# A change to a kernel

A Trainium2 kernel in raw Bass. Each change is traced through the code before it is run; then its result is given, and at the end why.

## The inputs

From the reference program:

~~~python
D_MODEL = 1024
BATCH = 1
SEQ = 128
DEPTH = 1
DEC_BATCH = 1
DEC_SEQ = 2048
PAST_LEN = 128
GRID_W = 64
D_MIX = D_MODEL
D_RNN = D_MIX // 2
D_HY = D_MIX - D_RNN
N_RNN_HEADS = 8
RNN_HEAD_DIM = D_RNN // N_RNN_HEADS
RG_CONV_W = 4
RG_C = 8.0
HY_CONV_W = 3
HY_ORDER = 2
HY_BANDS = 16
HY_EMB = 1 + 2 * HY_BANDS
HY_FH = 64
HY_DECAY_TARGET = 1e-2
HY_DECAY_PCT_SHORT = 0.3
HY_DECAY_PCT_LONG = 1.5
D_FF = ((8 * D_MODEL // 3 + 127) // 128) * 128
FFN_CONV_W = 3
D_IN = 2 * D_RNN + 3 * D_HY
N_MOD = 6
EPS = 1e-6
kernel_name = 'hymba_rglru_hyena_prefix_dit_step'
~~~

The reference program's inputs, by name, type and shape:

~~~text
x_prompt: float32 [1, 128, 1024]
x_sample: float32 [1, 2048, 1024]
state_rglru: float32 [1, 1, 2, 512]
c: float32 [1, 1024]
c_ctx: float32 [1024]
w_ada: float32 [1, 1024, 6144]
b_ada: float32 [1, 6144]
g_norm1: float32 [1, 1024]
g_norm2: float32 [1, 1024]
w_in: float32 [1, 1024, 2560]
rg_conv_w: float32 [1, 4, 512]
rg_conv_b: float32 [1, 512]
rg_gate_w: float32 [1, 2, 2, 8, 64, 64]
rg_gate_b: float32 [1, 2, 2, 512]
rg_a: float32 [1, 2, 512]
hy_conv_w: float32 [1, 3, 1536]
hy_conv_b: float32 [1, 1536]
hf_w1: float32 [1, 33, 64]
hf_b1: float32 [1, 64]
hf_w2: float32 [1, 64, 64]
hf_b2: float32 [1, 64]
hf_w3: float32 [1, 64, 2048]
hf_freq: float32 [1, 2, 64]
hy_bias: float32 [1, 2, 512]
g_rnn_out: float32 [1, 512]
g_hy_out: float32 [1, 512]
w_out: float32 [1, 1024, 1024]
w_up: float32 [1, 1024, 5632]
ffn_conv_w: float32 [1, 3, 3, 2816]
ffn_conv_b: float32 [1, 2816]
w_down: float32 [1, 2816, 1024]
g_final: float32 [1024]
~~~

## The kernel

This version passes the check below. Parts that the changes do not touch are left out, as marked.

~~~python
import math
from contextlib import ExitStack
import numpy as np
import concourse.bass as bass
from concourse import mybir
from concourse.alu_op_type import AluOpType as ALU
F32 = mybir.dt.float32
F32R = mybir.dt.float32r
ACT = mybir.ActivationFunctionType
P = 128
D_MODEL = 1024
KM = D_MODEL // P
SEQ_LAT, SEQ_CTX = 2048, 128
T = SEQ_LAT + SEQ_CTX
GRID_W = 64
GRID_H = SEQ_LAT // GRID_W
D_RNN = D_HY = 512
CT = D_RNN // P
D_FF = 2816
KF = D_FF // P
HY_BANDS = 16
HY_EMB = 1 + 2 * HY_BANDS
HY_FH = 64
N_MOD = 6
EPS = 1e-6
RG_C = 8.0
N_CONV = 4 * CT
N_IN = 5 * CT
TILE_BLOCKS = [(0, 4), (4, 4), (8, 4), (12, 3), (15, 2)]
TOKEN_BLOCKS = [(first * P, count * P) for first, count in TILE_BLOCKS]
NB = len(TOKEN_BLOCKS)
CTX_AT = SEQ_LAT
TT = T // P
POS_LAT, POS_CTX = 2 * SEQ_LAT, 2 * SEQ_CTX
POS = POS_LAT + POS_CTX
POS_HALF = POS // 2
POS_BLOCKS = [(s, min(512, POS_HALF - s)) for s in range(0, POS_HALF, 512)]
ROW_TILES = POS // P
PARAMS = {}
for _name, _width in (("g1", KM), ("g2", KM), ("go", KM), ("cw", 4 * N_CONV), ("cb", N_CONV),
                      ("gate_b", 4 * CT), ("rg_a", 2 * CT), ("h0", 2 * CT), ("hy_b", 2 * CT),
                      ("ffn_w", 9 * KF), ("ffn_b", KF), ("mlp_b", 2), ("mlp_f", 2),
                      ("ada_b", N_MOD * KM)):
    PARAMS[_name] = (sum(w for _, w in PARAMS.values()), _width)
N_PARAMS = sum(w for _, w in PARAMS.values())
SHIFT1, SCALE1, GATE1, SHIFT2, SCALE2, GATE2 = (KM * j for j in range(N_MOD))
LAT, CTX = 0, 1
FILLED = {"mlp": 3, "constants": 5, "act_c": 6, "hyena": 10}
ADA_EARLY = 2 * D_MODEL
LATE_TILES = N_MOD * KM - ADA_EARLY // P
LATE_PER_TURN = LATE_TILES // (2 * CT)
COND_COLS = 32
UNITS = ([(kind, n) for ct in range(CT) for kind, n in (("x", ct), ("y", ct), ("h", 2 * ct), ("h", 2 * ct + 1))]
# ... lines 54 to 61 stand in the diff
    def done(self, instruction):
        self.n += 1
        instruction.then_inc(self.sem, 1)
    def wait(self):
        self.engine.wait_ge(self.sem, self.start + self.n)
def segments(start, width):
    cut = min(max(CTX_AT, start), start + width)
    return [(s, w, m) for s, w, m in ((start, cut - start, LAT), (cut, start + width - cut, CTX)) if w]
def weight_buffers(sb, sem, zero, tag):
    return {
        "zero": zero[:].unsqueeze(2).broadcast_to([P, KM, P]),
        "whole": sb(tag + "_w_whole", [P, KM, P], F32),
        "hi": sb(tag + "_w_hi", [P, 2, KM, P], F32R),
        "lo": sb(tag + "_w_lo", [P, 2, KM, P], F32R),
        "loaded": sem(f"{tag}_w_loaded"),
        "hi_ready": sem(f"{tag}_w_hi_ready"),
        "ready": sem(f"{tag}_w_ready"),
        "block_done": sem(f"{tag}_block_done"),
    }
def weight_split(nc, pool, wb, n, u, first=False, free=None):
    pool.wait_ge(wb["loaded"], n * 16 + 16)
    if not first:
        pool.wait_ge(wb["block_done"], (n - 1) * NB if free is None else free)
    nc.gpsimd.tensor_tensor(wb["hi"][:, u], wb["whole"][:], wb["zero"], ALU.add).then_inc(wb["hi_ready"], 1)
    pool.wait_ge(wb["hi_ready"], n + 1)
    nc.gpsimd.tensor_tensor(wb["lo"][:, u], wb["whole"][:], wb["hi"][:, u].bitcast(F32),
                            ALU.subtract).then_inc(wb["ready"], 1)
ADA_CHUNKS, MLP_SLOTS = ADA_EARLY // 512, 4
HOME_AFTER = 4 * CT + 2
LAST_PARTS = [(2, [(0, 1000, 0)]), (4, [(1000, 1880, 1000)]),
              (5, [(1880, SEQ_LAT, 1880), (CTX_AT, T, PAD_AT_CTX - PAD_AT_LAT)])]
def by_position(t):
    return t.rearrange("p (t n) -> p t n", n=P)
def of_half(t, h, apart):
    if apart:
        return t[:, h * SEQ_LAT // 2:(h + 1) * SEQ_LAT // 2].rearrange("p (a b) -> p a b", b=32)
    return t[:, :SEQ_LAT].rearrange("p (a h b) -> p h a b", h=2, b=32)[:, h]
def in_proj(nc, sem, d, keep):
    with ExitStack() as ctx:
        def sb(name, shape, dt=F32):
            return ctx.enter_context(nc.sbuf_tensor(name, shape, dt))
        def psum(name, shape, dt=F32):
            return ctx.enter_context(nc.psum_tensor(name, shape, dt))
        xh_first, xl_first = (sb(q + "_first", [P, DIRECT, KM, P], F32R) for q in ("xh", "xl"))
        padded = sb("padded", [P, PAD_LEN])
        result = sb("in_result", [P, T])
        shared, x = keep["home"][:, :3 * T], keep["home"][:, 3 * T:]
        gate_w = sb("gate_w", [P, 4, P])
        gate_i = sb("rg_gate_i", [P, 2, 512])
        states = sb("rg_states", [P, CT, 2])
        columns_x = sb("in_columns", [P, TT])
        cond = sb("cond", [P, KM, 2])
        work = sb("softplus_work", [P, 6, 2 * CT])
        bf = sb("mlp_bf", [P, 2])
        sb("in_gap", [P, 16])
        wb = weight_buffers(sb, sem, keep["zero"], "in")
        with ExitStack() as lent:
            def borrowed(name, shape):
                return lent.enter_context(nc.sbuf_tensor(name, shape, F32))
            wada = borrowed("wada", [P, ADA_CHUNKS, KM, 512])
            ada_rows = borrowed("ada_rows_early", [P, 2, 512])[:, 0]
            feats, hidden = borrowed("feats", [P, POS_HALF]), borrowed("hidden", [P, POS_HALF])
            angle, turns = borrowed("angle", [P, MLP_SLOTS, 512]), borrowed("turns", [P, MLP_SLOTS, 512])
            w1, w2 = borrowed("mlp_w1", [P, P]), borrowed("mlp_w2", [P, P])
        xh_rest, xl_rest = (sb(q + "_rest", [P, TT - DIRECT, KM, P], F32R) for q in ("xh", "xl"))
        norm_banks, banks = psum("in_norm_banks", [P, 3, 512]), psum("in_banks", [P, NB, 512])
        ada_sums, ada_turned = banks[:, 4], norm_banks[:, 2, 0:ADA_EARLY // P * 2]
        def row(t):
            slot = t % 8
            return shared[:, slot * D_MODEL:(slot + 1) * D_MODEL] if slot < 6 else x[:, (slot - 6) * D_MODEL:(slot - 5) * D_MODEL]
        junk = result[:, T - D_MODEL:]
        def values(n):
            b, slot = n // KM, n % 4
            if slot < 2:
                return gate_i[:, slot]
            at, width = TOKEN_BLOCKS[b]
            if b == NB - 1:
# ... lines 139 to 144 stand in the diff
                return first[:, start:start + count, k]
            return rest[:, start - DIRECT:start - DIRECT + count, k]
        def by_tile(bank, b):
            return bank[:, :TILE_BLOCKS[b][1] * P].rearrange("p (t n) -> p t n", n=P)
        forward_h, decay, backward_h = (shared[:, j * T:(j + 1) * T] for j in range(3))
        gated_x = backward_h
        bank_free, result_ready, result_stored, x_ready, tap_done = (sem(q) for q in (
            "in_bank_free", "in_result_ready", "in_result_stored", "rg_x_ready", "in_tap_done"))
        gate_w_cleared, padded_cleared = sem("gate_w_cleared"), sem("padded_cleared")
        gate_w_loaded, y_loaded, mixed_stored, states_stored = (sem("rg_" + q) for q in (
            "gate_w_loaded", "y_loaded", "mixed_stored", "states_stored"))
        gate_mm, gate_done, decay_done, root_done, gated, x_gated = (sem("rg_" + q) for q in (
            "gate_mm", "gate_done", "decay_done", "root_done", "gated", "x_gated"))
        weighed, input_ready, scanned, state_done, summed, out_ready = (sem("rg_" + q) for q in (
            "weighed", "input_ready", "scanned", "state_done", "summed", "out_ready"))
        params, ident, mod, act_c = (keep[q] for q in ("params", "ident", "mod", "act_c"))
        shift, scale = mod[:, SHIFT1:SHIFT1 + KM, :], keep["scale1"]
        loaded, mlp_loaded, feats_loaded, hidden_stored = (sem(q) for q in (
            "mod_loaded", "mlp_loaded", "feats_loaded", "hidden_stored"))
        wada_loaded = [sem(f"ada_loaded{c}") for c in range(ADA_CHUNKS)]
        row_loaded = [sem(f"row_loaded{u}") for u in range(8)]
        filled, act_done, dve_step, bf_ready, pick_ready = (keep["filled"], sem("silu_and_exp_done"), sem("mod_dve_step"),
                                                            sem("mlp_bf_ready"), sem("pick_ready"))
        chunk_done, chunk_copied, chunk_turned, chunk_added, scale_ready = (sem("ada_" + q) for q in (
            "chunk_done", "chunk_copied", "chunk_turned", "chunk_added", "scale_ready"))
        mlp_mm, angle_ready, scaled, counted, turns_done, reduced, sine_done = (sem("mlp_" + q) for q in (
            "mm", "angle_ready", "scaled", "counted", "turns_done", "reduced", "sine_done"))
        squared, mean_ready, root_ready, rstd_ready, row_scaled, turned, value_ready, hi_ready, lo_ready = (
            sem("norm_" + q) for q in ("squared", "mean_ready", "root_ready", "rstd_ready", "row_scaled", "turned",
                                       "value_ready", "hi_ready", "lo_ready"))
        home_loaded = sem("hy_home_loaded")
        part_ready, parts_stored = sem("last_part_ready"), sem("last_part_stored")
        b0, f0 = PARAMS["mlp_b"][0], PARAMS["mlp_f"][0]
        npos, lag = len(POS_BLOCKS), 3
        flat = [(layer, b - lag * layer) for b in range(npos + lag) for layer in range(2) if 0 <= b - lag * layer < npos]
        two_pi_hi = 6.28125
        two_pi_lo = 2 * math.pi - two_pi_hi
        round_magic = 1.5 * 2.0 ** 23
        pi_below = 3.1415925
        cw0, cb0 = PARAMS["cw"][0], PARAMS["cb"][0]
        gb0, h00 = PARAMS["gate_b"][0], PARAMS["h0"][0]
        gates_of = {4 * ct + 2 * direction + 1: (ct, direction) for ct in range(CT) for direction in range(2)}
        def stores_before(n):
            return sum(kind != "x" for kind, _ in UNITS[:n])
        def x_before(n):
            return sum(kind == "x" for kind, _ in UNITS[:n])
        def pre_slot(kind, n):
            return n if kind == "h" else 3 * CT + n
        def gate_number(ct, direction, gate, b):
            return ((2 * ct + direction) * 2 + gate) * NB + b
        with nc.Block() as block:
            @block.sync
            def _(sp):
                def load_weights(n):
                    sp.dma_start(wb["whole"][:], d["w_in"][n]).then_inc(wb["loaded"], 16)
                def load_gate_weights(ct):
                    for half in range(2):
                        q = slice(64 * half, 64 * half + 64)
                        sp.dma_start(gate_w[q, :, q], d["gate_w"][ct][half]).then_inc(gate_w_loaded, 16)
# ... lines 204 to 217 left out
                for half in range(2):
                    at = half * HY_FH
                    to, of = slice(at, at + HY_FH), slice(half * POS_HALF, half * POS_HALF + POS_HALF)
                    sp.dma_start(w1[at:at + HY_EMB, to], d["mlp_w1"]).then_inc(mlp_loaded, 16)
                    sp.dma_start(w2[to, to], d["mlp_w2"]).then_inc(mlp_loaded, 16)
                    sp.dma_start(feats[at:at + HY_EMB], d["feats"][:, of]).then_inc(feats_loaded, 16)
# ... lines 224 to 238 left out
                sp.wait_ge(sine_done, 2 * npos)
# ... lines 240 to 284 left out
            def _(act):
                def evict(n):
                    kind, _ = UNITS[n]
                    if kind == "y":
                        if stores_before(n):
                            act.wait_ge(result_stored, 16 * stores_before(n))
                        for b, (s, w) in enumerate(TOKEN_BLOCKS):
                            act.wait_ge(wb["block_done"], n * NB + b + 1)
                            nc.scalar.activation(result[:, s:s + w], banks[:, b, :w],
                                                 ACT.Gelu_apprx_tanh).then_inc(bank_free, 1)
                        act.wait_ge(bank_free, n * NB + NB)
                        act.sem_inc(result_ready, 1)
                        return
                    if stores_before(n):
                        act.wait_ge(result_ready, stores_before(n))
                    if x_before(n):
                        act.wait_ge(x_ready, x_before(n))
                    for b, (s, w) in enumerate(TOKEN_BLOCKS):
                        act.wait_ge(wb["block_done"], n * NB + b + 1)
                        for at, width, m in segments(s, w):
                            to = at + (PAD_AT_LAT if m == LAT else PAD_AT_CTX - CTX_AT)
                            last = nc.scalar.activation(padded[:, to:to + width], banks[:, b, at - s:at - s + width],
                                                        ACT.Copy)
                        last.then_inc(bank_free, 1)
                def gates(ct, direction):
                    job = 2 * ct + direction
                    root = (forward_h, backward_h)[direction]
                    if direction:
                        act.wait_ge(input_ready, job)
                    elif ct:
                        act.wait_ge(mixed_stored, 16 * ct)
                    for gate in range(2):
                        at = gb0 + (2 * direction + gate) * CT + ct
                        for b, (s, w) in enumerate(TOKEN_BLOCKS):
                            n = gate_number(ct, direction, gate, b)
                            act.wait_ge(gate_mm, n + 1)
                            if gate == 0:
                                to = root[:, s:s + w]
                            elif direction == 0:
                                to = gated_x[:, s:s + w]
                            else:
                                to = gate_i[:, b % 2, :w]
                                if ct * NB + b >= 2:
                                    act.wait_ge(x_gated, ct * NB + b - (b >= 2) * 1 if b >= 2 else ct * NB)
                            nc.scalar.activation(to, norm_banks[:, n % 3, :w], ACT.Sigmoid,
                                                 bias=params[:, at:at + 1]).then_inc(gate_done, 1)
                    at = direction * CT + ct
                    act.wait_ge(gate_done, gate_number(ct, direction, 1, 0))
                    if job:
                        act.wait_ge(scanned, 2 * job)
                    nc.scalar.activation(decay, root, ACT.Exp, scale=keep["nsp8"][:, at:at + 1]).then_inc(decay_done, 1)
                    act.wait_ge(decay_done, 2 * job + 1)
                    nc.scalar.activation(root, root, ACT.Tanh, scale=keep["sp4"][:, at:at + 1]).then_inc(decay_done, 1)
                    act.wait_ge(decay_done, 2 * job + 2)
                    nc.scalar.activation(root, root, ACT.Sqrt).then_inc(root_done, 1)
                def scale_angle(n):
                    layer, b = flat[n]
                    w = POS_BLOCKS[b][1]
# ... lines 343 to 349 stand in the diff
                    layer, b = flat[n]
                    s, w = POS_BLOCKS[b]
                    act.wait_ge(angle_ready, n + 1)
                    nc.scalar.activation((hidden if layer else feats)[:, s:s + w], angle[:, n % MLP_SLOTS, :w],
                                         ACT.Sin).then_inc(sine_done, 1)
                def copy_chunk(c):
                    act.wait_ge(chunk_done, c + 1)
                    if c:
                        act.wait_ge(chunk_turned, c)
                    nc.scalar.activation(ada_rows, ada_sums, ACT.Copy).then_inc(chunk_copied, 1)
                def square(t):
                    act.wait_ge(row_loaded[t % 8], 16 * (t // 8 + 1))
                    if t:
                        act.wait_ge(squared, t)
                    nc.scalar.activation(junk, row(t), ACT.Square, accum_out=columns_x[:, t:t + 1]).then_inc(squared, 1)
                def root(b):
                    first, count = TILE_BLOCKS[b]
                    act.wait_ge(mean_ready, b + 1)
                    nc.scalar.activation(columns_x[:, first:first + count], columns_x[:, first:first + count],
                                         ACT.Sqrt).then_inc(root_ready, 1)
                def scale_last(b):
                    t = sum(TILE_BLOCKS[b]) - 1
                    act.wait_ge(rstd_ready, b + 1)
                    nc.scalar.activation(row(t), row(t), ACT.Copy, scale=columns_x[:, t:t + 1]).then_inc(row_scaled, 1)
                def high(b, k):
                    n = KM * b + k
                    act.wait_ge(value_ready, n + 1)
                    nc.scalar.activation(in_block(xh_first, xh_rest, b, k), by_tile(values(n), b),
                                         ACT.Copy).then_inc(hi_ready, 1)
                def evict_first(i):
                    u, b = FIRST_UNITS[i]
                    s, w = TOKEN_BLOCKS[b]
                    bank = banks[:, i % NB]
                    act.wait_ge(wb["block_done"], i + 1)
                    if u:
                        nc.scalar.activation(result[:, s:s + w], bank[:, :w], ACT.Copy).then_inc(bank_free, 1)
                        return
                    for at, width, m in segments(s, w):
                        to = at + (PAD_AT_LAT if m == LAT else PAD_AT_CTX - CTX_AT)
                        last = nc.scalar.activation(padded[:, to:to + width], bank[:, at - s:at - s + width], ACT.Copy)
                    last.then_inc(bank_free, 1)
                act.wait_ge(loaded, 48)
                act.wait_ge(filled, FILLED["act_c"])
                nc.scalar.activation(act_c[:, :, 0:2], cond[:], ACT.Silu).then_inc(act_done, 1)
                act.wait_ge(dve_step, 1)
                nc.scalar.activation(work[:, 1, :], work[:, 0, :], ACT.Exp).then_inc(act_done, 1)
                act.wait_ge(bf_ready, 1)
                for n in range(8):
                    if n >= 4:
                        sine(n - 4)
                    scale_angle(n)
                    if n in (4, 6):
                        copy_chunk((4, 6).index(n))
                for t in range(sum(TILE_BLOCKS[0])):
                    square(t)
                copy_chunk(2)
                sine(4)
                root(0)
                scale_last(0)
                copy_chunk(3)
                for b in range(NB):
                    if b == 2:
                        act.wait_ge(hidden_stored, 32)
                        act.wait_ge(padded_cleared, 1)
                    for k in range(KM):
                        high(b, k)
                        if b == 0 and k in (1, 3):
                            sine(5 + k // 2)
                            scale_angle(8 + k // 2)
# ... lines 419 to 425 stand in the diff
                        if b and k == 4 and b + 1 < NB:
                            root(b + 1)
                            scale_last(b + 1)
                    if b == 0:
                        sine(9)
# ... lines 431 to 437 stand in the diff
                gates(*gates_of[1])
                for n in range(2, N_IN):
                    evict(n)
                    if n in gates_of:
                        gates(*gates_of[n])
            @block.vector
            def _(dve):
                own = Steps(dve, tap_done)
                def convolve_last(n):
                    kind, tile = UNITS[n]
                    dve.wait_ge(result_stored, 16 * stores_before(n))
                    for part, (evicted, spans) in enumerate(LAST_PARTS):
                        dve.wait_ge(bank_free, n * NB + evicted)
                        for tap in range(1, 4):
                            at_w = cw0 + (CT + tile) * 4 + tap
                            weight = params[:, at_w:at_w + 1]
                            for lo, hi, at in spans:
                                source, out = padded[:, at + tap:at + tap + hi - lo], result[:, lo:hi]
                                if tap == 1:
                                    last = nc.vector.tensor_scalar(out, source, weight,
                                                                   params[:, cb0 + CT + tile:cb0 + CT + tile + 1],
                                                                   ALU.mult, ALU.add)
                                else:
                                    last = nc.vector.scalar_tensor_tensor(out=out, in0=source, scalar=weight, in1=out,
                                                                          op0=ALU.mult, op1=ALU.add)
                            if tap < 3:
                                own.done(last)
                                own.wait()
                            elif part < len(LAST_PARTS) - 1:
                                last.then_inc(part_ready, 1)
                            else:
                                last.then_inc(result_ready, 1)
                def convolve(n):
                    kind, tile = UNITS[n]
                    channel, first_tap, y = (tile, 0, x) if kind == "x" else (CT + tile, 1, result)
                    dve.wait_ge(bank_free, n * NB + NB if n else FIRST_UNITS.index((0, NB - 1)) + 1)
                    if kind == "x":
                        if tile:
                            dve.wait_ge(out_ready, tile)
                    elif stores_before(n):
                        dve.wait_ge(result_stored, 16 * stores_before(n))
                    for tap in range(first_tap, 4):
                        at_w = cw0 + channel * 4 + tap
                        weight = params[:, at_w:at_w + 1]
                        spans = [(padded[:, at + tap:at + tap + width], y[:, to:to + width]) for to, at, width in (
                            (0, 0, SEQ_LAT), (CTX_AT, PAD_AT_CTX - PAD_AT_LAT, SEQ_CTX))]
                        if kind == "h" and tile < CT:
                            spans[:1] = [(of_half(padded[:, tap:], h, False), of_half(y, h, True)) for h in range(2)]
                        for source, out in spans:
                            if tap == first_tap:
                                last = nc.vector.tensor_scalar(out, source, weight,
                                                               params[:, cb0 + channel:cb0 + channel + 1],
                                                               ALU.mult, ALU.add)
                            else:
                                last = nc.vector.scalar_tensor_tensor(out=out, in0=source, scalar=weight, in1=out,
                                                                      op0=ALU.mult, op1=ALU.add)
                        if tap < 3:
                            own.done(last)
# ... lines 496 to 564 left out
                def slot(t, n):
                    return t[:, n % MLP_SLOTS, :POS_BLOCKS[flat[n][1]][1]]
                def count_turns(n):
                    dve.wait_ge(scaled, n + 1)
                    nc.vector.tensor_scalar(slot(turns, n), slot(angle, n), 1 / (2 * math.pi), round_magic,
                                            ALU.mult, ALU.add).then_inc(counted, 1)
                def subtract_turns(n):
                    value, k = slot(angle, n), slot(turns, n)
                    dve.wait_ge(turns_done, n + 1)
                    for step, part in enumerate((two_pi_hi, two_pi_lo)):
                        nc.vector.scalar_tensor_tensor(out=value, in0=k, scalar=-part, in1=value,
                                                       op0=ALU.mult, op1=ALU.add).then_inc(reduced, 1)
                        dve.wait_ge(reduced, 2 * n + step + 1)
# ... lines 578 to 656 left out
                        scale_rows(1)
                for n in range(N_IN):
                    if n == N_IN - 1:
                        convolve_last(n)
                    elif UNITS[n][0] != "y":
                        convolve(n)
                    if n in gates_of:
                        scan(*gates_of[n])
            @block.gpsimd
            def _(pool):
                def gate_x(ct, direction):
                    if direction == 0:
                        pool.wait_ge(gate_done, gate_number(ct, 1, 0, 0))
                        nc.gpsimd.tensor_tensor(gated_x, gated_x, x[:], ALU.mult).then_inc(gated, 1)
                        return
                    pool.wait_ge(gated, ct + 1)
                    for b, (s, w) in enumerate(TOKEN_BLOCKS):
                        pool.wait_ge(gate_done, gate_number(ct, 1, 1, b) + 1)
                        nc.gpsimd.tensor_tensor(x[:, s:s + w], x[:, s:s + w], gate_i[:, b % 2, :w],
                                                ALU.mult).then_inc(x_gated, 1)
                for cleared in (w1, w2, feats):
                    nc.gpsimd.memset(cleared[:], 0.0).then_inc(filled, 1)
                nc.gpsimd.memset(keep["ones"][:], 1.0).then_inc(filled, 1)
                nc.gpsimd.memset(keep["zero"][:], 0.0).then_inc(filled, 1)
                nc.gpsimd.memset(act_c[:], 0.0).then_inc(filled, 1)
                nc.gpsimd.memset(gate_w[:], 0.0).then_inc(gate_w_cleared, 1)
                nc.gpsimd.memset(padded[:], 0.0).then_inc(padded_cleared, 1)
                pool.wait_ge(filled, FILLED["act_c"])
                for n, (layer, b) in enumerate(flat):
                    pool.wait_ge(counted, n + 1)
                    count = turns[:, n % MLP_SLOTS, :POS_BLOCKS[b][1]]
                    nc.gpsimd.tensor_scalar(count, count, -round_magic, None, ALU.add).then_inc(turns_done, 1)
                    if n in (5, 7):
                        weight_split(nc, pool, wb, n // 7, n // 7, first=True)
                for n in range(2, N_IN):
                    weight_split(nc, pool, wb, n, n % 2, free=FIRST_UNITS.index((0, NB - 1)) + 1 if n == 2 else None)
                    if n - 2 in gates_of:
                        gate_x(*gates_of[n - 2])
                pool.wait_ge(mixed_stored, 16 * CT)
                pool.wait_ge(hidden_stored, 32)
                upper, lower = by_position(keep["hidden"][HY_FH:]), by_position(keep["hidden"][:HY_FH])
                pool.wait_ge(wb["ready"], N_IN)
                for n, part in enumerate((upper[:, :33, :HY_FH], upper[:, 32, HY_FH:], lower[:, :32, HY_FH:], lower[:, 33])):
                    nc.gpsimd.memset(part, 0.0).then_inc(filled, 1)
                    pool.wait_ge(filled, FILLED["act_c"] + n + 1)
            @block.tensor
            def _(pe):
                def chunk(c):
                    pe.wait_ge(wada_loaded[c], 16)
                    if c:
                        pe.wait_ge(chunk_copied, c)
                    for k in range(KM):
                        group = k % 4
                        q = slice(COND_COLS * group, COND_COLS * group + COND_COLS)
                        last = pe.matmul(ada_sums[q], act_c[:, k], wada[:, c, k], start=(k < 4), stop=(k >= 4))
                    last.then_inc(chunk_done, 1)
                def mlp(n):
                    layer, b = flat[n]
# ... lines 715 to 723 stand in the diff
                    if c:
                        pe.wait_ge(chunk_added, c)
                    else:
                        pe.wait_ge(pick_ready, 4)
                    for j in range(4):
                        last = pe.matmul(ada_turned[:, 8 * c + 2 * j:8 * c + 2 * j + 2], ada_rows[:, j * P:j * P + P],
                                         keep["pick"][:], start=True, stop=True)
                    last.then_inc(chunk_turned, 1)
                def turn(b, k):
                    n = KM * b + k
                    first, count = TILE_BLOCKS[b]
                    pe.wait_ge(row_scaled, first + count)
                    if n == 2:
                        pe.wait_ge(chunk_added, ADA_CHUNKS)
                    if n >= 3:
                        pe.wait_ge(value_ready, n - 2)
                    for t in range(count):
                        last = pe.transpose(norm_banks[:, n % 3, t * P:t * P + P], row(first + t)[:, k * P:k * P + P], ident[:])
                    last.then_inc(turned, 1)
                def product(out, b, u, parts=range(KM)):
                    pieces = [(wb["hi"], xh_first, xh_rest), (wb["hi"], xl_first, xl_rest), (wb["lo"], xh_first, xh_rest)]
                    for k in parts:
                        for j, (weight, first, rest) in enumerate(pieces):
                            last = pe.matmul(by_tile(out, b), weight[:, u, k], in_block(first, rest, b, k),
                                             start=(k == 0 and j == 0), stop=(k == KM - 1 and j == 2))
                    if k == KM - 1:
                        last.then_inc(wb["block_done"], 1)
                def first_product(i, k):
# ... lines 752 to 759 stand in the diff
                            pe.wait_ge(bank_free, i - NB + 1)
                    pe.wait_ge(lo_ready, KM * b + k + 1)
                    product(banks[:, i % NB], b, u, [k])
                def unit(n):
                    pe.wait_ge(wb["ready"], n + 1)
                    for b in range(NB):
                        if n == 2 and b == 3:
                            gate_products(*gates_of[1])
                        pe.wait_ge(bank_free, (n - 1) * NB + b + 1)
                        product(banks[:, b], b, n % 2)
                def gate_products(ct, direction):
                    pe.wait_ge(x_ready, ct + 1)
                    pe.wait_ge(gate_w_loaded, 32 * (ct + 1))
                    for gate in range(2):
                        for b, (s, w) in enumerate(TOKEN_BLOCKS):
                            n = gate_number(ct, direction, gate, b)
                            if n >= 3:
                                pe.wait_ge(gate_done, n - 2)
                            pe.matmul(norm_banks[:, n % 3, :w], gate_w[:, 2 * direction + gate, :], x[:, s:s + w],
                                      start=True, stop=True).then_inc(gate_mm, 1)
                pe.wait_ge(mlp_loaded, 64)
                pe.wait_ge(feats_loaded, 32)
                pe.wait_ge(act_done, 1)
                for n in range(8):
                    mlp(n)
                    if n in (3, 5, 7):
                        chunk((3, 5, 7).index(n))
                    if n in (4, 6):
                        turn_chunk((4, 6).index(n))
                turn_chunk(2)
                chunk(3)
                turn(0, 0)
                turn(0, 1)
                turn_chunk(3)
                for b in range(NB):
                    todo = [(i, k) for i in FIRST_WINDOWS[b] for k in range(KM)]
                    for k in range(2 if b == 0 else 0, KM):
# ... lines 797 to 805 stand in the diff
                    for k in range(KM):
                        first_product(i, k)
                for n in range(2, N_IN):
                    if n > 2 and n - 1 in gates_of:
                        gate_products(*gates_of[n - 1])
                    unit(n)
def interleave(*lists):
    keyed = [((i + 0.5) / len(x), n, i) for n, x in enumerate(lists) for i in range(len(x))]
    return [lists[n][i] for _, n, i in sorted(keyed)]
def moved(stages, *names):
    out = []
    for stage, j in stages:
        out.append((stage, j))
        if stage in names:
            out.append((stage + "_send", j))
            if j >= 2:
                out.append((stage + "_fetch", j - 2))
            if j == 7:
                out += [(stage + "_fetch", 6), (stage + "_fetch", 7)]
    return out
def one_ahead(producer, consumer):
    return [(producer, 0)] + [x for j in range(8) for x in ((producer, j + 1), (consumer, j)) if x[1] < 8]
def numbered(stage, *which):
    return [(stage, j) for j in which]
CONV_FIRST = (numbered("turn_rows", 0, 1) + numbered("first", 0, 1) + numbered("turn_rows", 2) + numbered("first", 2, 3)
              + numbered("turn_rows", 3) + numbered("first", 4, 5, 6, 7))
CONV_MIDDLE = (numbered("second", 0, 1, 2, 3) + [x for j in range(4) for x in (("back1", j), ("second", j + 4))]
               + numbered("back1", 4, 5, 6, 7))
CONV_LAST = (numbered("turn_pairs", 0, 1, 2, 3) + numbered("back2", 0) + numbered("turn_pairs", 4, 5) + numbered("back2", 1)
             + numbered("turn_pairs", 6, 7) + numbered("back2", 2, 3))
FILTER_FIRST, FILTER_SECOND = one_ahead("taps", "f_first"), numbered("f_second", *range(8))
CONV_CHAIN = CONV_FIRST + CONV_MIDDLE + CONV_LAST
FILTER_CHAIN = FILTER_FIRST + FILTER_SECOND
BATCHES = {"turn_rows": 4, "first": 8, "second": 8, "back1": 8, "turn_pairs": 8, "back2": 4, "taps": 8, "f_first": 8, "f_second": 8,
           "ctx_turn": 1, "ctx_forward": 1, "ctx_back": 1, "ctx_taps": 1, "ctx_filter": 1,
           "ada": LATE_PER_TURN, "ada_turn": LATE_PER_TURN}
def ada(j):
    return [("ada", j), ("ada_turn", j)]
MOVED = ("first", "f_first")
TAPS_IN_FIRST, IN_GAP = 2, 14
CTX_FORWARD = [("ctx_turn", 0), ("ctx_taps", 0), ("ctx_forward", 0)]
SEND_FIRST = moved([("bulk_first", 0)] + CONV_FIRST, *MOVED)
SEND_FIRST_AND_TAPS = moved([("bulk_first", 0)] + CONV_FIRST[:2] + FILTER_FIRST[:1] + CONV_FIRST[2:5] + FILTER_FIRST[1:2]
                            + CONV_FIRST[5:], *MOVED)
FILTER_ONCE = moved(interleave(FILTER_FIRST, [("ctx_taps", 0)]) + [("load_second", 0)], *MOVED)
WITH_FILTER = (CONV_MIDDLE[:2] + FILTER_FIRST[IN_GAP:IN_GAP + 1] + CONV_MIDDLE[2:3] + FILTER_FIRST[IN_GAP + 1:]
               + CONV_MIDDLE[3:4] + interleave(CONV_MIDDLE[4:], ada(1) + ada(2)))
LAST_HALF = ([("bulk_last", 0)] + interleave(CONV_LAST, FILTER_SECOND[:6], ada(3) + [("ctx_back", 0)])
             + interleave(FILTER_SECOND[6:], [("ctx_filter", 0)]))
def from_taps(n):
    return moved(interleave(FILTER_FIRST[n:IN_GAP], CTX_FORWARD + ada(0)) + WITH_FILTER + LAST_HALF, *MOVED)
FIRST_TURN, BOTH = from_taps(0), SEND_FIRST_AND_TAPS + from_taps(TAPS_IN_FIRST)
ONLY_CONV = moved([("ctx_turn", 0), ("ctx_forward", 0)] + ada(0) + ada(1) + CONV_MIDDLE + ada(2)
                  + interleave(CONV_LAST, ada(3) + [("ctx_back", 0)]), *MOVED)
SLOT_ROWS = [j % 2 * 4 + j // 2 for j in range(8)]
def across(rows):
    return rows.rearrange("(k s) i c -> (s i) k c", s=4)
def eighths(t, j, apart):
    order = "p (h a b) -> p h a b" if apart else "p (a h b) -> p h a b"
    return t[:, :SEQ_LAT].rearrange(order, h=2, b=32)[:, :, :, 8 * j:8 * j + 8]
def hyena(nc, sem, d, keep, finished):
    with ExitStack() as ctx:
        def sb(name, shape, dt=F32):
            return ctx.enter_context(nc.sbuf_tensor(name, shape, dt))
# ... lines 870 to 1317 left out
def down_memory(nc):
    with ExitStack() as ctx:
        def sb(name, shape, dt=F32):
            return ctx.enter_context(nc.sbuf_tensor(name, shape, dt))
# ... lines 1322 to 1337 left out
    before = DOWN_GROUPS[g - 1]
# ... lines 1339 to 1348 left out
def ffn_down(nc, sem, d, keep, memory, up):
    column, gate, gain, h, hh, hl, gated = (memory[q] for q in ("column", "gate", "gain", "h", "hh", "hl", "gated"))
    banks = up["banks"]
# ... lines 1352 to 1369 left out
    def bank(i, half):
        return banks[:, 2 * (3 - i % 4) + half]
# ... lines 1372 to 1386 left out
    def spare(i):
        pair = 3 - (3 * (i // 3) + 2) % 4
        return banks.rearrange("p (s n) c -> p s (n c)", n=2)[:, pair]
# ... lines 1390 to 1602 left out
def out_and_up(nc, sem, d, keep, finished, down_sem):
    pitch = GRID_W + 2
    memory = down_memory(nc)
    with ExitStack() as ctx:
        def sb(name, shape, dt=F32):
            return ctx.enter_context(nc.sbuf_tensor(name, shape, dt))
# ... lines 1609 to 1617 left out
        banks = ctx.enter_context(nc.psum_tensor("out_up_banks", [P, 8, 512], F32))
        wb = weight_buffers(sb, sem, keep["zero"], "up")
        with ExitStack() as lent:
            def borrowed(name, shape, dt=F32):
                return lent.enter_context(nc.sbuf_tensor(name, shape, dt))
# ... lines 1623 to 1636 left out
        acc, turned_banks, sums = banks[:, 0:5], banks[:, 5:7], banks[:, 7, 0:2]
        factor_bank, gate_bank = banks[:, 0:5], banks[:, 5:7]
# ... lines 1639 to 1647 left out
        x_squared, x_mean, x_root, x_rstd, x_scaled, x_turned = (sem("up_x_" + q) for q in (
            "squared", "mean", "root", "rstd", "scaled", "turned"))
# ... lines 1650 to 1679 left out
        down = ffn_down(nc, down_sem, d, keep, memory, {
            "banks": banks, "h": h[:], "lo_ready": lo_ready, "x_stored": x_stored, "h_ready": h_ready, "h_stored": h_stored,
            "block_done": wb["block_done"], "gate_out": gate_out, "factor_free": factor_free,
            "gate_rows_stored": gate_rows_stored})
        with nc.Block() as block:
# ... lines 1685 to 1770 left out
            def _(act):
# ... lines 1772 to 1807 left out
                def lower(t):
# ... lines 1809 to 1814 left out
                    for k in range(KM // 2):
                        last = nc.scalar.activation(xn[:, slot, k], turned_banks[:, 0, k * P:k * P + P], ACT.Identity,
# ... lines 1817 to 2183 left out
def filter_tables():
# ... lines 2185 to 2187 left out
    feats, decay = np.zeros((HY_EMB, POS), f32), np.zeros((CT, P, ROW_TILES, P), f32)
    m = np.arange(P)
    for rt in range(ROW_TILES):
# ... lines 2191 to 2197 left out
        angle = omega[:, None] * bands[None, :]
        feats[:, rt * P:rt * P + P] = np.concatenate([t[:, None], np.cos(angle), np.sin(angle)], 1).T
# ... lines 2200 to 2202 left out
    return feats, decay
# ... lines 2204 to 2242 left out
def layout(x_prompt, x_sample, state_rglru, c, c_ctx, w_ada, b_ada, g_norm1, g_norm2, w_in, rg_conv_w, rg_conv_b,
# ... lines 2244 to 2261 left out
    feats, decay = filter_tables()
    up = units(w_up[0])
    arrays = {
# ... lines 2265 to 2276 left out
        "ident": np.eye(P, dtype=f32), "feats": feats, "decay": decay,
# ... lines 2278 to 2299 left out
~~~

## The check

Each version is built for the chip and then run in the instruction-level simulator with its race detector on. The run must end, and the outputs must be finite and agree with the reference within bounds. A version can fail by a data race, a semaphore race, a deadlock, NaN or inf, wrong values, a read of memory that it has not written, or a refusal by the build. The simulator fills memory that was never written with NaN and refuses most reads of bytes that still belong to an earlier tile.

## Change 1, to the kernel above

~~~diff
--- before.py
+++ after.py
@@ -54,8 +54,10 @@
          + [("h", n) for n in range(2 * CT, 3 * CT)])
 PAD_AT_LAT, PAD_AT_CTX = 2, 2 + SEQ_LAT + 3
 PAD_LEN = PAD_AT_CTX + SEQ_CTX + 1
-FIRST_UNITS = [(0, 0), (0, 1), (1, 0), (0, 2), (1, 1), (0, 3), (1, 2), (0, 4), (1, 3), (1, 4)]
-FIRST_WINDOWS = [[], [0], [1, 2], [3, 4], [5, 6]]
+FIRST_UNITS = [(0, 0), (1, 0), (0, 1), (1, 1), (0, 2), (1, 2), (0, 3), (1, 3), (0, 4), (1, 4)]
+FIRST_WINDOWS = [[0], [1], [2, 3], [4, 5], [6, 7]]
+FIRST_EVICTIONS = [[], [0], [1], [2], [3, 4]]
+MLP_BANKS = 4
 class Steps:
     def __init__(self, engine, sem, start=0):
         self.engine, self.sem, self.start, self.n = engine, sem, start, 0
@@ -139,6 +141,8 @@
                 first = PAD_AT_LAT + 1536 + (slot - 2) * width
                 return padded[:, first:first + width]
             return padded[:, PAD_AT_LAT + 1536:PAD_AT_LAT + 2048] if slot == 2 else result[:, 512:1024]
+        def mlp_bank(n):
+            return banks[:, MLP_BANKS - 1 - n % MLP_BANKS]
         def in_block(first, rest, b, k):
             start, count = TILE_BLOCKS[b]
             if start < DIRECT:
@@ -343,7 +347,7 @@
                     act.wait_ge(mlp_mm, n + 1)
                     if n >= MLP_SLOTS:
                         act.wait_ge(sine_done, n - MLP_SLOTS + 1)
-                    nc.scalar.activation(angle[:, n % MLP_SLOTS, :w], banks[:, n % 4, :w], ACT.Identity,
+                    nc.scalar.activation(angle[:, n % MLP_SLOTS, :w], mlp_bank(n)[:, :w], ACT.Identity,
                                          bias=bf[:, layer:layer + 1],
                                          scale=params[:, f0 + layer:f0 + layer + 1]).then_inc(scaled, 1)
                 def sine(n):
@@ -419,7 +423,7 @@
                         if b == 0 and k in (5, 6):
                             sine(7 + k - 5)
                         if k == 5 and b:
-                            for i in FIRST_WINDOWS[b - 1]:
+                            for i in FIRST_EVICTIONS[b]:
                                 evict_first(i)
                         if b + 1 < NB and k < TILE_BLOCKS[b + 1][1]:
                             square(TILE_BLOCKS[b + 1][0] + k)
@@ -431,7 +435,7 @@
                         root(1)
                         scale_last(1)
                 act.wait_ge(lo_ready, KM * NB)
-                for i in range(FIRST_WINDOWS[NB - 1][0], 2 * NB):
+                for i in range(FIRST_EVICTIONS[NB - 1][-1] + 1, 2 * NB):
                     evict_first(i)
                 act.wait_ge(bank_free, 2 * NB)
                 nc.scalar.activation(result[:], result[:], ACT.Gelu_apprx_tanh).then_inc(result_ready, 1)
@@ -715,9 +719,9 @@
                     s, w = POS_BLOCKS[b]
                     if layer == 1:
                         pe.wait_ge(sine_done, flat.index((0, b)) + 1)
-                    if n >= 4:
-                        pe.wait_ge(scaled, n - 3)
-                    pe.matmul(banks[:, n % 4, :w], (w2 if layer else w1)[:], feats[:, s:s + w],
+                    if n >= MLP_BANKS:
+                        pe.wait_ge(scaled, n - MLP_BANKS + 1)
+                    pe.matmul(mlp_bank(n)[:, :w], (w2 if layer else w1)[:], feats[:, s:s + w],
                               start=True, stop=True).then_inc(mlp_mm, 1)
                 def turn_chunk(c):
                     pe.wait_ge(chunk_copied, c + 1)
@@ -752,8 +756,8 @@
                     u, b = FIRST_UNITS[i]
                     if k == 0:
                         pe.wait_ge(wb["ready"], u + 1)
-                        if i < 4:
-                            pe.wait_ge(sine_done, 2 * npos)
+                        if i < MLP_BANKS:
+                            pe.wait_ge(scaled, max(n for n in range(2 * npos) if MLP_BANKS - 1 - n % MLP_BANKS == i) + 1)
                         if i == 4:
                             pe.wait_ge(chunk_copied, ADA_CHUNKS)
                         if i >= NB:
@@ -797,9 +801,8 @@
                         turn(b, k)
                         if b == 0 and k in (2, 5):
                             mlp(8 + k // 5)
-                        for step in todo[:1]:
-                            first_product(*step)
-                        todo = todo[1:]
+                        if b:
+                            first_product(*todo.pop(0))
                     for step in todo:
                         first_product(*step)
                 for i in range(FIRST_WINDOWS[NB - 1][-1] + 1, 2 * NB):
~~~

### Trace

1. Hunks in order.
- `FIRST_UNITS` now alternates units per block. `FIRST_WINDOWS` becomes `[[0],[1],[2,3],[4,5],[6,7]]`, and `FIRST_EVICTIONS` and `MLP_BANKS = 4` are new.
- `mlp_bank(n)` maps MLP step n to PSUM bank 3 - n%4.
- `scale_angle` reads that bank.
- ACT evicts `FIRST_EVICTIONS[b]` at k == 5, and the tail starts at `FIRST_EVICTIONS[4][-1] + 1` = 5.
- PE `mlp` writes the mirrored bank and waits on `scaled`.
- `first_product` for i < 4 waits on `scaled` instead of `sine_done` 10.
- The PE loop skips products during the b = 0 turns and pops one per turn afterwards.

2. MLP steps. npos is 5 (2176 columns: four of 512, one of 128). `flat` is (0,0),(0,1),(0,2),(0,3),(1,0),(0,4),(1,1),(1,2),(1,3),(1,4) for n = 0..9. The banks are 3,2,1,0,3,2,1,0,3,2. Step n = 4 reuses bank 3 after `scaled` ≥ 1, and n = 9 reuses bank 2 after `scaled` ≥ 6, which is step 5's reader. Writer and reader use the same function, so reuse is guarded.

3. Product banks against MLP banks. The generator gives:
- i = 0: last n = 7, `scaled` ≥ 8.
- i = 1: n = 6, `scaled` ≥ 7.
- i = 2: n = 9, `scaled` ≥ 10.
- i = 3: n = 8, `scaled` ≥ 9.
Does any later MLP matmul land on bank 0 once product 0 has begun? PE issues mlp(8) at k = 2 and mlp(9) at k = 5, both before product 0, and they use banks 3 and 2. Bank 0's last reader is `scale_angle(7)`, covered by 8. Bank 4 (i = 4) held `ada_sums`; `chunk_copied` ≥ 4 covers it.

4. Did the dropped `sine_done` wait protect SBUF too? Products 0 and 1 read block 0. `xh_first`/`xl_first` and the weight buffers are allocated outside `lent`. Blocks kept in `rest` overlie `feats`, `hidden` and `wada`; ACT writes block 2 there only after `hidden_stored` 32, and the products wait for `lo_ready`. DIRECT's value is not printed, but which block goes where is unchanged. No PE read depended on the dropped wait.

5. PE order, first trip. b = 0: turns 2..7, mlp(8), mlp(9), then product 0 with k = 0..7, needing `lo_ready` 1..8. b = 1: `todo` has exactly 8 entries, so eight pops succeed, each after turn(1,k). b = 2, 3, 4 have 16 entries: eight popped, eight trailing. The tail is `range(8, 10)`. Products 0..9 each run once, in order.

6. Can product 0 deadlock? It now sits before turn(1,0). In the old code product 0 was interleaved with the turns of block 1. If DVE made value 8 before low part 7, PE would wait for `lo_ready` 8 while DVE waited for `turned` 9. The DVE loop is left out, apart from its last line `scale_rows(1)`, directly before `for n in range(N_IN)`. turn(1,0) waits for `row_scaled` ≥ 8. ACT's matching `scale_last(1)` stands after its block 0 trip, and `scale_rows(1)` at that indentation fits the same place. No trailing low part is printed after the loop. This favours low parts finishing inside their own block, but it does not prove it. The printed part shows no cycle. ACT's high(0,7) needs value 8, from turn(0,7), already issued. mlp(9) needs sine 4 and `scaled` ≥ 6, both reached early.

7. Weights: `ready` ≥ 1 and ≥ 2 come from Pool at n = 5 and n = 7, with `first=True`, so no product is needed. No cycle there.

8. ACT evictions.
- b = 1, k = 5: evict 0 waits `block_done` ≥ 1; product 0 precedes turn(1,0).
- b = 2: evict 1; product 1 ended with window 1.
- b = 3: evict 2; product 2 is in window 2.
- b = 4: evict 3 and 4; product 4 is in window 3.
- tail: 5..9.
PE's needs: product 5 `bank_free` ≥ 1 (evicted at b = 1), product 6 ≥ 2 (b = 2), product 7 ≥ 3 (b = 3), products 8 and 9 ≥ 4 and ≥ 5 (b = 4). Each eviction needs only earlier products, so the waits descend.

9. Evict 0 writes `padded[2:514]` at b = 1, yet `act.wait_ge(padded_cleared, 1)` stands at b == 2. Does Pool's memset of `padded` race it? `values(n)` for n = 2 is `padded[:, PAD_AT_LAT+1536:...]`, a write in block 0 on which `value_ready` 3 depends. That write conflicts with the same whole-buffer memset, so in the version that passes it must be ordered after it. ACT's high(0,2) waits `value_ready` ≥ 3 before evict 0, so ACT inherits that order. The producer's own wait is among the omitted lines; the inference rests on the base being race-free.

10. Staging overlaps. Values use `padded[1538:2050]` and, for blocks 0..3, `result[512:1024]`; `junk` is `result[1152:2176]`.
- Evict 1, unit 1 block 0: `result[0:512]`, clear of both.
- Evict 2, unit 0 block 1: `padded[514:1026]`, clear.
- Evict 3, unit 1 block 1: `result[512:1024]`, at b = 4, k = 5. Block 3's last value there is n = 31. ACT has passed `value_ready` ≥ 38 by then. The old code evicted (1,1) at the same place, and its product waited only for `lo_ready` 16, so no stronger order was lost.
- Evict 4, unit 0 block 2: `padded[1026:1538]`, ends exactly where staging begins.
- Evict 5, unit 1 block 2: touches `junk`, but runs after ACT's wait for `lo_ready` 40, which follows all squares.
- Evict 6, `padded[1538:1922]`: after `lo_ready` 40.

11. Derived counts. `FIRST_UNITS.index((0, NB-1)) + 1` is now 9. Pool's split of unit 2 into slot 0 waits `block_done` ≥ 9: all unit 0 products done. `convolve(0)` waits `bank_free` ≥ 9: evict 8 done. Unit 2 bank b waits `bank_free` ≥ 6 + b, evict 5 + b, the same bank. Unit 3's split waits for 10. The gelu over `result` waits for 10.

12. Weighing. Banks, counts and overlaps close. The riskiest new access is evict 0 into `padded` ahead of ACT's own clear wait, closed by `act.wait_ge(value_ready, n + 1)`. The remaining doubt is the hidden DVE order around low part 7, which could deadlock product 0. The printed lines lean towards completion, so a pass is expected.

Verdict before the run: it passes the check (chance of passing: 80 in 100).

### Result

The version passed the check. It also gave the right result on a Trainium2 chip.

## Why change 1 passed

A near version deadlocked:

~~~text
DeadlockException: Deadlock detected!
simulate(): machine quiescent with 12 timeline(s) still parked — deadlock:
  Core 0: PE waits for DVE, DVE waits for PE.
  The program has branches, so an instruction said to be still to come may never run.
  Core 0: PE is stuck at I-1994 (Matmult, kernel.py:750): norm_lo_ready (Sem168) is 8 and must be >= 9. DVE I-1150 (TensorTensor, kernel.py:618) would add 1, but comes 4 instructions after I-1144, where DVE is stuck; 31 more instructions would add to it.
[cut]
~~~

From that version to this one:

~~~diff
--- before.py
+++ after.py
@@ -55,6 +55,7 @@
 PAD_AT_LAT, PAD_AT_CTX = 2, 2 + SEQ_LAT + 3
 PAD_LEN = PAD_AT_CTX + SEQ_CTX + 1
-FIRST_UNITS = [(0, 0), (0, 1), (1, 0), (0, 2), (1, 1), (0, 3), (1, 2), (0, 4), (1, 3), (1, 4)]
-FIRST_WINDOWS = [[0], [1], [2, 3], [4], [5, 6]]
+FIRST_UNITS = [(0, 0), (1, 0), (0, 1), (1, 1), (0, 2), (1, 2), (0, 3), (1, 3), (0, 4), (1, 4)]
+FIRST_WINDOWS = [[0], [1], [2, 3], [4, 5], [6, 7]]
+FIRST_EVICTIONS = [[], [0], [1], [2], [3, 4]]
 MLP_BANKS = 4
 class Steps:
@@ -423,5 +424,5 @@
                             sine(7 + k - 5)
                         if k == 5 and b:
-                            for i in FIRST_WINDOWS[b - 1]:
+                            for i in FIRST_EVICTIONS[b]:
                                 evict_first(i)
                         if b + 1 < NB and k < TILE_BLOCKS[b + 1][1]:
@@ -435,5 +436,5 @@
                         scale_last(1)
                 act.wait_ge(lo_ready, KM * NB)
-                for i in range(FIRST_WINDOWS[NB - 1][0], 2 * NB):
+                for i in range(FIRST_EVICTIONS[NB - 1][-1] + 1, 2 * NB):
                     evict_first(i)
                 act.wait_ge(bank_free, 2 * NB)
~~~

The order could most easily break at the popped product in `first_product(*todo.pop(0))`, which runs directly after `turn(b, k)` and waits `lo_ready` ≥ `KM * b + k + 1`, where b is the product's own block.

The near version has `FIRST_WINDOWS[1] = [1]` and `FIRST_UNITS[1] = (0, 1)`. After turn(1,0), PE therefore waits for `lo_ready` ≥ 9, a low part of the block it is still turning. The message shows exactly that: `norm_lo_ready` "is 8 and must be >= 9". DVE is parked 4 instructions before the increment, waiting for PE. Likely it wants a later `turned`, because values run ahead of low parts; the message does not name that wait and the DVE loop is left out.

This version makes product 1 `(1, 0)`, which needs at most 8. Popped products are 1, 2, 4 and 6, on blocks 0, 1, 2 and 3 in windows 1 to 4. Trailing products 3, 5 and 7 are also on block b - 1, and products 8 and 9, on block 4, come after all turns. So no product stands between turns of the block it reads.

Product 0 stands before turn(1,0) in both versions. The near run passed it with `lo_ready` at 8, so its low parts do not need block 1's turns. The deciding rule comes from the code and the message.

The trace in hindsight. No single step decided it. Steps 5 and 6 came nearest: step 6 named the right kind of cycle, a low part behind a later turn, but only for product 0. Step 5 counted the pops ("eight pops succeed") without comparing each popped product's block with the turns still to come, which is what the near version got wrong.

Step 6 is false in "mlp(9) needs sine 4": `flat[9]` is (1, 4) and `flat.index((0, 4)) + 1` is 6, so sine(5) is needed. ACT issues it after high(0,1), so there is still no cycle. Step 10's ground for "no stronger order was lost" is incomplete: the old eviction of (1, 1) waited for `block_done` ≥ 5, which also covered product 3 on block 2 and so `lo_ready` 24, while the products that the new one counts waited for at most 16. Neither count reaches the 32 of n = 31, so the difference does not decide that overlap.

Steps 6 and 9 rested on left-out DVE lines, and step 4 on the unprinted DIRECT. The near run settles step 6's doubt about low part 7. The pass leaves no race reported at `padded`.

To carry over. When matrix products are moved between the turns that feed a software pipeline, compare the block each product waits for with the turns already issued. A product that waits on the block still being turned can deadlock if the producer runs its values ahead of its low parts.
